# A change to a kernel

A Trainium2 kernel in raw Bass. Each change is traced through the code before it is run; then its result is given, and at the end why.

## The inputs

From the reference program:

~~~python
D_MODEL = 1024
BATCH = 1
SEQ = 256
DEPTH = 1
HEAD_DIM = 64
N_HEADS_FOX = 8
N_HEADS_DIL = 8
D_FOX = N_HEADS_FOX * HEAD_DIM
D_DIL = N_HEADS_DIL * HEAD_DIM
D_MIX = D_FOX + D_DIL
D_PROJ = 3 * D_FOX + 3 * D_DIL + N_HEADS_FOX
DIL_PATTERNS = ((128, 1), (512, 4), (2048, 16))
BLOCK = 128
ROPE_THETA = 10000.0
N_GROUPS = 4
EXPERTS_PER_GROUP = 8
N_EXPERTS = N_GROUPS * EXPERTS_PER_GROUP
TOP_K_INNER = 2
D_EXPERT = 512
EPS = 1e-6
NEG = -1e30
FORGET_BIAS_INIT = 3.0
DEPTH_2 = 2
GRID_W = 64
CTX_LEN = 256
N_DIFF_HEADS = 6
DIFF_HEAD_DIM = 64
DIFF_V_DIM = 2 * DIFF_HEAD_DIM
N_FOURIER_GROUPS = 4
FOURIER_GROUP_DIM = 64
ATTN_QK_W = N_DIFF_HEADS * 2 * DIFF_HEAD_DIM
ATTN_V_W = N_DIFF_HEADS * DIFF_V_DIM
FOURIER_W = N_FOURIER_GROUPS * FOURIER_GROUP_DIM
EVEN_IN_W = 2 * ATTN_QK_W + ATTN_V_W + FOURIER_W
EVEN_MIX_W = ATTN_V_W + FOURIER_W
CONV_K = 3
N_EXPERTS_2 = 16
EC_CAPACITY_FACTOR = 2
D_EXPERT_2 = 1024
ROPE_BASE = 10000.0
Q_BLOCK = 128
N_ODD = DEPTH_2 // 2
def setup_inputs(seed=0):
    out = dict(first_inputs(seed))
    for name, value in second_inputs(seed + 1).items():
        if name != "x":
            out[name + "_2"] = value
    return out
def setup_inputs(seed=0):
    import zlib
    import numpy as np
    out = dict(_drawn_inputs(seed))
    spreads = {}
    factors = {'q_norm_fox': 4.823,
     'k_norm_fox': 3.163,
     'q_norm_dil': 2.936,
     'k_norm_dil': 3.381,
     'out_norm_fox': 2.724,
     'out_norm_dil': 3.616,
     'b_router_group': 8.0,
     'b_router_expert': 4.656,
     'norm_mix_2': 5.848,
     'norm_ffn_2': 6.842,
     'attn_q_norm_2': 8.0,
     'attn_k_norm_2': 8.0,
     'lam_q1_2': 3.204,
     'lam_k1_2': 3.01,
     'lam_q2_2': 4.155,
     'lam_k2_2': 3.607,
     'attn_subln_2': 8.0}
    for name, (base, spread) in spreads.items():
        noise = np.random.default_rng([zlib.crc32(name.encode()), seed]).standard_normal(out[name].shape)
        drawn = base * np.exp(spread * noise) if base else spread * noise
        out[name] = __import__('jax').numpy.asarray(drawn.astype(out[name].dtype))
    for name, factor in factors.items():
        out[name] = (out[name] * factor).astype(out[name].dtype)
    return out
~~~

## The kernel

This version passes the check below. Parts that the changes do not touch are left out, as marked.

~~~python
from contextlib import ExitStack
import numpy as np
import concourse.bass as bass
from concourse import mybir
F32 = mybir.dt.float32
I32 = mybir.dt.int32
ALU = mybir.AluOpType
ACT = mybir.ActivationFunctionType
AX = mybir.AxisListType
P = 128
S = 256
T = S // P
D = 1024
KD = D // P
NC = 512
HD = 64
EPS = 1e-6
NEG = -1e30
SLOTS = 6
C = 32
E1, E2 = 32, 16
GE = 4
G1 = 4
PC = 7
ARENA = 12288
HEAD = 8192
UPPER = 4096
# ... lines 28 to 34 stand in the diff
class Mixture:
    def __init__(self, steps, ne, nf, nd, arrived, done, first, done0, k0, scale, shift, gate, fresh, stage):
        self.stage, self.lent = stage, LENT[stage]
        self.guests = GUESTS if stage == 1 else {}
# ... lines 39 to 41 left out
        self.first, self.done0, self.k0 = first, done0, k0
# ... lines 43 to 45 left out
def rope_tables(ang, half):
    sign = np.where((np.arange(HD) // half) % 2 == 0, -1.0, 1.0)
    return np.cos(ang), np.sin(ang) * sign
def constants():
    p = np.arange(P)
    blocks = lambda a: a.reshape(T, P, -1).transpose(1, 0, 2).reshape(P, -1)
    q, k = np.arange(S)[:, None], np.arange(S)[None, :]
    d = q - k
    causal = np.where(d >= 0, 0.0, NEG)
    count = sum(((d >= 0) & (d % r == 0) & (d // r <= P)).astype(np.float64) for r in (1, 4, 16))
    dilated = np.where(count > 0, np.log(np.maximum(count, 1.0)), NEG)
    pos = np.arange(S, dtype=np.float32)
    inv = (1.0 / (np.float32(10000.0) ** (np.arange(0, HD, 2, dtype=np.float32) / np.float32(HD)))).astype(np.float32)
    a1 = pos[:, None] * inv[None, :]
    cos1, sin1 = rope_tables(np.concatenate([a1, a1], 1), HD // 2)
    nf = HD // 4
    inv2 = (np.float32(10000.0) ** (-np.arange(nf, dtype=np.float32) / np.float32(nf))).astype(np.float32)
    ar = np.floor(pos / HD).astype(np.float32)[:, None] * inv2
    ac = (pos % HD).astype(np.float32)[:, None] * inv2
    cos2, sin2 = rope_tables(np.concatenate([ar, ar, ac, ac], 1), nf)
    ws = 2 * np.pi * ((np.arange(S)[:, None] * np.arange(S)) % S) / S
    wd = 2 * np.pi * ((np.arange(HD)[:, None] * np.arange(HD)) % HD) / HD
    two = np.eye(2)
# ... lines 69 to 75 stand in the diff
        "chan": np.concatenate([np.kron(two, np.cos(wd)), np.kron(two, np.sin(wd))], 1),
        "dftc": blocks(np.cos(ws) / np.sqrt(S * HD)), "dfts": blocks(-np.sin(ws) / np.sqrt(S * HD)),
    }
    at, cols = {}, 0
    for name, a in parts.items():
        at[name] = (cols, a.shape[1])
        cols += a.shape[1]
    return at, np.concatenate([a.astype(np.float32) for a in parts.values()], 1)
CONST_AT, CONST = constants()
COLS = ["norm_mix", "norm_ffn", "out_norm", "norm_mix0", "norm_mix1", "norm_ffn0", "norm_ffn1", "subln", "c", "c_ctx",
        "b00", "b01", "b03", "b04", "b10", "b11", "b13", "b14", "conv0", "conv1", "conv2", "b_forget"]
ROWS = ["q_fox", "k_fox", "q_dil", "k_dil", "q_att", "k_att", "lam_q1", "lam_k1", "lam_q2", "lam_k2", "b_router"]
ROW_W = [HD] * 10 + [G1 + E1]
ROW_AT = dict(zip(ROWS, np.cumsum([0] + ROW_W[:-1]).tolist()))
# ... lines 90 to 99 left out
    items, at = [], {}
# ... lines 101 to 104 left out
        at[stage, n] = len(items)
# ... lines 106 to 112 left out
    after = [[], [(0, 0)], [], [(0, 1)], [(1, 0), (1, 1)], [(3, 0), (3, 1)]]
# ... lines 114 to 126 left out
    after = [[], [(2, 0)], [(2, 1), (4, 0)], [(4, 1)], [(5, 0), (5, 1)], [(6, 0), (6, 1), (7, 0), (7, 1)]]
# ... lines 128 to 135 left out
    after = [[(8, 0), (8, 1)], [(9, 0)], [(9, 1), (10, 0)], [(10, 1), (11, 0), (11, 1)], [], []]
# ... lines 137 to 146 left out
def transformer_blocks(nc, x, ctx_in, w_in, w_out, w_gate, w_up, w_down, ada_w, ada_b, attn_w_in, attn_w_out,
                       conv_w_in, conv_w_out, moe_w_gate, moe_w_up, moe_w_down, router, const_in, cols_in, rows_in, out):
    items, ITEM = plan_items()
    stack = ExitStack()
    with stack:
        def sb(name, shape, dt=F32):
            return stack.enter_context(nc.sbuf_tensor(name, shape, dt))
        def sem(name):
            return stack.enter_context(nc.semaphore(name))
        bank = [stack.enter_context(nc.psum_tensor(f"bank{i}", [P, NC], F32)) for i in range(8)]
        ring_all = sb("ring", [P, SLOTS, KD, NC])
        ring = [ring_all[:, i, :, :] for i in range(SLOTS)]
        n_const = CONST.shape[1]
        room = sb("room", [P, n_const + D + sum(ROW_W)])
        cb, ada_acc, rows = room[:, 0:n_const], room[:, n_const:n_const + D], room[:, n_const + D:]
        cols = sb("cols", [P, len(COLS), KD])
        router_sb = sb("router_sb", [P, KD, G1 + E1 + 2 * E2 + 8])
        low = sb("low", [P, 2 * T * D])
        xn = low[:, 0:T * D].rearrange("p (t d) -> p t d", d=D)
        hT = low[:, T * D:].rearrange("p (k s) -> p k s", s=S)
        h = sb("h", [P, T, D])
        gate_rows = sb("gate_rows", [P, 2, 2, D])
        gate_strips = sb("gate_strips", [P, QW])
# ... lines 170 to 178 stand in the diff
        arena_at = [0]
        def carve(*shape, at=None):
            n = int(np.prod(shape))
            if at is not None:
# ... lines 183 to 191 left out
        def const(name):
            a, n = CONST_AT[name]
            return cb[:, a:a + n]
        def row(name, n=HD):
            return rows[:, ROW_AT[name]:ROW_AT[name] + n]
        def col(name):
            return cols[:, COLS.index(name), :]
        ident = const("ident")
# ... lines 200 to 226 left out
        first_loaded, const_loaded, ctx_loaded, half_loaded = (sem(n + "_loaded") for n in ("first", "const", "ctx", "half"))
# ... lines 228 to 230 left out
        def dve_step(ins):
            chain_at["dve"] += 1
            ins.then_inc(dve_chain, 1)
            nc.vector.wait_ge(dve_chain, chain_at["dve"])
# ... lines 235 to 258 left out
        def norm_act(j, src, i, ready):
# ... lines 260 to 264 left out
            nc.scalar.activation(dst[:, 0, :], src[:, 0, :], ACT.Square, scale=float(D) ** -0.5, accum_out=ss[:, 0:1]).then_inc(sq_done[0], 1)
# ... lines 266 to 269 left out
        def norm_dve(j, src, i, ready):
# ... lines 271 to 275 left out
            nc.vector.tensor_tensor_reduce(out=dst[:, 1, :], in0=src[:, 1, :], in1=src[:, 1, :], scale=1.0 / D, scalar=EPS,
                                           op0=ALU.mult, op1=ALU.add, accum_out=ss[:, 1:2]).then_inc(sq_done[1], 1)
# ... lines 278 to 292 left out
        def keep_pe(n, b=0):
            for _ in range(n):
                nc.tensor.matmul(IDLE[b][:, 0:P], some, some, start=True, stop=True)
# ... lines 296 to 312 left out
        def tr_act(i, t, dst, scale, shift, banks=TR):
            nc.scalar.wait_ge(tr_done, 4 * i + 2 * t + 1)
            for k in range(4):
                bias = zero_col[:, 0:1] if shift is None else shift[:, k:k + 1]
# ... lines 317 to 319 left out
        def tr_dve(i, t, dst, scale, shift, banks=TR):
            nc.vector.wait_ge(tr_done, 4 * i + 2 * t + 2)
            for k in range(4, KD):
                bias = zero_col[:, 0:1] if shift is None else shift[:, k:k + 1]
# ... lines 324 to 369 left out
                    last = nc.tensor.matmul(banks[0][32 * j:32 * j + 32, 0:QW], const("ones")[:, 0:C], acc[:, j * QW:(j + 1) * QW],
                                            start=True, stop=True)
            elif sec % 6 == G_M:
                for n in range(2):
                    last = nc.tensor.matmul(banks[n][:, :], const("ones"), acc[:, n * NC:(n + 1) * NC], start=True, stop=True)
# ... lines 375 to 378 left out
        def ada_use_dve(j, banks):
# ... lines 380 to 387 left out
            if sec == G_M:
# ... lines 389 to 391 left out
                dve.tensor_tensor(g[:, NC:D], g[:, NC:D], banks[1][:, :], ALU.add).then_inc(ada_used, 1)
# ... lines 393 to 404 left out
        def heads(name, units, sq, qn, tmp, first_ready, banks):
# ... lines 406 to 479 left out
            def gain_dve(u):
# ... lines 481 to 489 left out
                dve.tensor_tensor(view(qn[:, q % 2, 0:n]), view(banks[u % NB][:, 0:n]),
                                  r8.unsqueeze(2).broadcast_to([P, nh, HD]), ALU.mult).then_inc(qns, 1)
# ... lines 492 to 499 left out
                if un["rope"]:
                    dve.wait_ge(qgs, q + 1)
                    dve.tensor_tensor(view(qn[:, q % 2, 0:n]), view(sq[:, q % 2, 0:n]),
                                      un["rope"][0].unsqueeze(1).broadcast_to([P, nh, HD]), ALU.mult).then_inc(cosd, 1)
            def rot_pool(u):
# ... lines 505 to 508 left out
                _, sin, half = un["rope"]
# ... lines 510 to 601 left out
        sp_pr_pt = carve(6 * S)
# ... lines 603 to 636 left out
        def lambda_act():
            nc.scalar.wait_ge(lam_steps, 1)
            nc.scalar.activation(small[:, 12:14], small[:, 12:14], ACT.Exp).then_inc(lam_steps, 1)
# ... lines 640 to 653 left out
        def forget_sum_pe():
            nc.tensor.wait_ge(forget_steps, FG_COPIED)
            nc.tensor.matmul(FG, const("stack")[:, C - 8:C], fs, start=True, stop=True).then_inc(forget_steps, 1)
# ... lines 657 to 660 left out
        def forget_act():
            nc.scalar.wait_ge(forget_steps, FG_Z)
            nc.scalar.activation(fa[0:8, :], fa[0:8, :], ACT.Exp, scale=-1.0).then_inc(forget_steps, 1)
            nc.scalar.wait_ge(forget_steps, FG_EXP)
            nc.scalar.activation(fa[0:8, :], fa[0:8, :], ACT.Ln, bias=const("ones")[0:8, 0:1]).then_inc(forget_steps, 1)
# ... lines 666 to 686 left out
        def bias_dve(n):
            nc.vector.wait_ge(cb_mm, n + 1)
            for t in range(T):
                w = P * (t + 1)
                nc.vector.tensor_tensor((bias1 if t else bias0)[:, 2 * n:2 * n + 2, :],
                                        TR[n % 2][:, :].rearrange("p (h k) -> p h k", k=S)[:, :, 0:w],
                                        const(f"causal{t}").unsqueeze(1).broadcast_to([P, 2, w]), ALU.add).then_inc(cb_done, 1)
# ... lines 694 to 711 left out
        def max_dve(u):
# ... lines 713 to 720 left out
            bias = const(f"dilated{t}") if br else (bias1 if t else bias0)[:, hd, :]
            nc.vector.tensor_tensor_reduce(out=sp[:, u % 2, 0:w], in0=bank[2 + u % 2][:, 0:w], in1=bias, scale=-1.0, scalar=3e38,
                                           op0=ALU.add, op1=ALU.min, accum_out=negm[:, u:u + 1]).then_inc(at_m, 1)
        def exp_act(u):
# ... lines 725 to 729 left out
            nc.scalar.activation(pr[:, u % 2, 0:w], sp[:, u % 2, 0:w], ACT.Exp, bias=negm[:, u:u + 1], scale=-1.0,
                                 accum_out=lsum[:, u:u + 1]).then_inc(at_e, 1)
# ... lines 732 to 760 left out
        def out1_dve(g):
            dve = nc.vector
            t, br, _ = att1[8 * g]
            rl = small[:, 96:104]
            dve.wait_ge(at_v, 8 * (g + 1))
            dve.wait_ge(at_e, 8 * (g + 1))
            dve_step(nc.vector.reciprocal(rl, lsum[:, 8 * g:8 * g + 8]))
            nc.vector.tensor_tensor(h[:, t, br * NC:(br + 1) * NC].rearrange("p (h d) -> p h d", d=HD),
                                    bank[5][:, :].rearrange("p (h d) -> p h d", d=HD),
                                    rl.unsqueeze(2).broadcast_to([P, 8, HD]), ALU.mult).then_inc(at_o, 1)
        def out1_act(g):
            t, br, _ = att1[8 * g]
# ... lines 773 to 775 left out
            nc.scalar.activation(sq_junk[:, :], h[:, t, br * NC:(br + 1) * NC], ACT.Square,
                                 accum_out=small[:, 104 + g:105 + g]).then_inc(at_q, 1)
        out1_root = {}
        def out1_sum_dve(g):
            nc.vector.wait_ge(at_q, g + 1)
            sums_added(small[:, 104 + g:105 + g], NC)
            out1_root[g] = chain_at["sums"]
        def out1_norm_dve(g):
            t, br, _ = att1[8 * g]
            sl = h[:, t, br * NC:(br + 1) * NC]
            nc.vector.wait_ge(roots_done, out1_root[g])
            nc.vector.tensor_scalar(sl, sl, small[:, 108 + g:109 + g], float(NC) ** 0.5, ALU.mult, ALU.mult).then_inc(at_n, 1)
        def out1_pool(g):
# ... lines 789 to 805 stand in the diff
            return bank[4 if g == 3 and k >= 2 else 7][:, k * P:(k + 1) * P]
        def turn_out1_pe(g):
            pe = nc.tensor
            t, br, _ = att1[8 * g]
# ... lines 810 to 815 left out
            for k in range(4):
                last = nc.tensor.transpose(turned_out1(g, k), h[:, t, br * NC + k * P:br * NC + (k + 1) * P], ident)
            last.then_inc(on_tr, 1)
        def put_out1_act(g):
            t, br, _ = att1[8 * g]
            nc.scalar.wait_ge(on_tr, g + 1)
            for k in range(2 if g == 3 else 4):
                last = nc.scalar.activation(hT[:, 4 * br + k, t * P:(t + 1) * P], turned_out1(g, k), ACT.Identity,
                                            bias=zero_col[:, 0:1], scale=on_cols[:, 4 * br + k:4 * br + k + 1])
            last.then_inc(on_act, 1)
        def put_out1_dve(g):
            if g < 3:
                return
            t, br, _ = att1[8 * g]
# ... lines 830 to 895 left out
        def unit_gain_dve(n):
# ... lines 897 to 903 left out
            v.tensor_tensor(per_head(csq), per_head(ck[n]), row("k_att").unsqueeze(1).broadcast_to([P, 8, HD]), ALU.mult).then_inc(cu_gained, 1)
# ... lines 905 to 914 left out
        def ctx_load_act():
# ... lines 916 to 920 left out
            nc.scalar.dma_start(rows[:, c:c + 2 * HD], rows_in[:, c:c + 2 * HD].broadcast_to([P, 2 * HD])).then_inc(ctx_loaded, 16)
        def ctx_square_act():
            nc.scalar.wait_ge(ctx_loaded, 64)
            for t in range(T):
                nc.scalar.activation(ctx_junk, ctx_rows[t], ACT.Square, scale=float(D) ** -0.5, accum_out=ctx_ss[:, t:t + 1]).then_inc(ctx_sq, 1)
# ... lines 926 to 937 left out
        def ctx_turn_pe(t, e):
# ... lines 939 to 941 left out
            for b in range(2):
                for k in range(4 * b, 4 * b + 4):
                    last = nc.tensor.transpose(CT[b][:, (k % 4) * P:(k % 4 + 1) * P], ctx_rows[t][:, k::KD], ident)
                last.then_inc(ctx_tr, 1)
        def ctx_put_act(t):
# ... lines 947 to 949 left out
            for k in range(4):
                last = nc.scalar.activation(ctxT[:, k, t * P:(t + 1) * P], CT[0][:, k * P:(k + 1) * P], ACT.Identity,
                                            bias=mod_ctx[:, 0, k:k + 1], scale=mod_ctx[:, 1, k:k + 1])
# ... lines 953 to 964 left out
        def attend1(s):
# ... lines 966 to 970 left out
                yield "values", s - 3
            g, at = divmod(s - 10, 8)
            if g >= 0 and at < 3:
# ... lines 974 to 981 stand in the diff
            yield "proj", (0, 0, 4)
            yield "proj", (1, 0, 4)
            for u in range(6):
                yield "proj", (u, 4 if u < 2 else 0, KD)
                yield "sum", u
                if u:
                    yield "ada_add", 1
# ... lines 989 to 992 left out
                yield "ada_add", ADDS_EARLY[u] - (1 if u else 0)
                if u >= 2:
                    yield "tr", u - 2
            for u in range(6, 12):
# ... lines 997 to 1005 left out
                yield "ada_add", 2 if u < 8 else 1
                if u == 11:
                    yield "bias", 0
                    yield "bias", 1
                yield "proj", (u, 3, 6)
                yield from attend1(s + 1)
                yield "ada_add", 1 if u < 10 else 2
                if u > 6:
                    yield "tr", u - 1
                if u == 11:
                    yield "bias", 2
                    yield "bias", 3
# ... lines 1018 to 1020 left out
                yield "ada_add", 1
# ... lines 1022 to 1025 left out
            yield "out_norm", 3
            yield "turn_out", 3
            yield "out_mm", (0, 1, 0)
        def block1_pe():
# ... lines 1030 to 1039 stand in the diff
                elif what == "forget":
                    if i == 0:
                        forget_strips_pe()
                    elif i == 1:
# ... lines 1044 to 1053 left out
                elif what == "bias":
# ... lines 1055 to 1068 left out
        def load_gate_act(l):
            nc.scalar.dma_start(gate_rows[:, 1, 0, :], ada_b[l:l + 1, G_M * D:(G_M + 1) * D].broadcast_to([P, D])).then_inc(gate_loaded[l][0], 16)
        def load_strips_act(l):
            for j in range(4):
                at = G_F * D + j * QW
# ... lines 1074 to 1085 stand in the diff
                nc.scalar.activation(condT[:, :, c], col(name), ACT.Silu).then_inc(cond_done, 1)
            act.wait_ge(const_loaded, 48)
            lambda_act()
            for what, i in steps1():
# ... lines 1090 to 1103 left out
                    copy_act(i)
                elif what == "out":
                    out1_act(i)
                elif what == "turn_out":
# ... lines 1108 to 1114 stand in the diff
            for name in ("k_fox", "k_dil"):
                dve_step(nc.vector.tensor_scalar(row(name), row(name), float(HD) ** 0.5, None, ALU.mult))
            lambda_dve()
            w1 = router_sb[:, :, 0:G1 + E1]
            dve_step(nc.vector.tensor_tensor(w1, w1, col("norm_ffn").unsqueeze(2).broadcast_to([P, KD, G1 + E1]), ALU.mult))
            for what, i in steps1():
# ... lines 1121 to 1133 left out
                elif what == "ada_add":
# ... lines 1135 to 1137 left out
                elif what == "bias":
# ... lines 1139 to 1163 left out
        act_s = carve(KD, C)
        z_s = carve(QW)
        scaled = carve(T, GE * C)
        wselT = carve(2, S)
        assert arena_at[0] <= UPPER
        r_temps = [carve(T, E1, at=UPPER - 2 * S + n * T * E1) for n in range(6)]
        logits = carve(T, G1 + E1)
# ... lines 1171 to 1174 left out
        rankm, comb = (room[:, spare + n * T * E1:spare + (n + 1) * T * E1].rearrange("p (t e) -> p t e", e=E1) for n in range(2))
        assert spare + 2 * T * E1 <= n_const + D + ROW_AT["b_router"]
# ... lines 1177 to 1180 left out
        lg_mm, rt_act, rt_dve, rk_mm = sem("logits_mm"), sem("route_act"), sem("route_dve"), sem("rank_mm")
# ... lines 1182 to 1187 left out
        LG = [bank[1], bank[0]]
        shift_row = router_sb[:, 0, E2:2 * E2]
        def logits_pe(m, c0, n, banks):
            pe, i = nc.tensor, 2 * m + 1
# ... lines 1192 to 1199 stand in the diff
                    nc.tensor.matmul(LG[0][:, P:P + n], const("ones"), shift_row, start=True, stop=True)
                for k in range(KD):
                    last = nc.tensor.matmul(LG[t][:, 0:n], hT[:, k, t * P:(t + 1) * P], router_sb[:, k, c0:c0 + n],
                                            start=(k == 0), stop=(k == KD - 1))
                last.then_inc(lg_mm, 1)
# ... lines 1205 to 1212 stand in the diff
                nc.vector.wait_ge(norm_roots[t], 2 * m + 2)
                ins = nc.vector.scalar_tensor_tensor(logits[:, t, 0:n], LG[t][:, 0:n], rs[:, t:t + 1], extra, ALU.mult, ALU.add)
                dve_step(ins)
        def router_dve(l):
            v = nc.vector
            w = router_sb[:, :, G1 + E1 + l * E2:G1 + E1 + (l + 1) * E2]
            spent = router_sb[:, :, 0:E2]
            v.wait_ge(ada_used, job_at[6 * l + SC_F, 0] + 1)
            dve_step(v.tensor_tensor(spent, w, mod[:, l, 2, :].unsqueeze(2).broadcast_to([P, KD, E2]), ALU.mult))
            dve_step(v.tensor_reduce(shift_row, spent.rearrange("p k e -> p e k"), AX.X, ALU.add))
# ... lines 1223 to 1286 stand in the diff
        aff = r_temps[0][:, :, 0:E2]
        workT, maskT, slotT = (xgT[0:E2, 2 * n:2 * n + 2, :].rearrange("p a b -> p (a b)") for n in range(3))
# ... lines 1289 to 1331 stand in the diff
        kind1, kind2 = ([sem(f"{kind}_{n}") for n in STEPS] for kind in ("m1", "m2"))
        y_closed = sem("y_closed")
        GU = [bank[0], bank[1]]
        SUMS, WT = bank[2], bank[3]
        XG = [bank[0], bank[1], bank[2], bank[3]]
# ... lines 1337 to 1354 left out
        for stage in (2, 3):
            at = ITEM["moe", stage - 1]
            for i in range(6 * E2):
# ... lines 1358 to 1394 left out
        def gather_act(M, k, g, r):
            for kk in range(0, KD, 2):
                nc.scalar.wait_ge(M.gathered, nth_group(M, KD * g + kk + 1, KD, r, k))
                bias = zero_col[:, 0:1] if M.shift is None else M.shift[:, kk:kk + 1]
                nc.scalar.activation(xgT[:, gathered_at(M, g) + kk, :], XG[kk % 4][:, 0:GE * C], ACT.Identity, bias=bias,
                                     scale=M.scale[:, kk:kk + 1]).then_inc(M.xg_act, 1)
        def gather_dve(M, k, g, r):
            v = nc.vector
            for kk in range(1, KD, 2):
                v.wait_ge(M.gathered, nth_group(M, KD * g + kk + 1, KD, r, k))
                bias = zero_col[:, 0:1] if M.shift is None else M.shift[:, kk:kk + 1]
                v.tensor_scalar(xgT[:, gathered_at(M, g) + kk, :], XG[kk % 4][:, 0:GE * C], M.scale[:, kk:kk + 1], bias,
                                ALU.mult, ALU.add).then_inc(M.xg_dve, 1)
        def select_dve(M, k, g, r, looped):
# ... lines 1409 to 1420 left out
            iota = const("iota").unsqueeze(1).unsqueeze(1).broadcast_to([P, T, GE, C])
            rank = rank.unsqueeze(3).broadcast_to([P, T, GE, C])
            v.tensor_tensor(four(scaled[:, :, :]), iota, rank, ALU.is_equal).then_inc(M.sel, 1)
            v.wait_ge(M.sel, nth_group(M, 2 * g + 1, 2, r, k))
            v.tensor_tensor(scaled[:, :, :], scaled[:, :, :], rs.unsqueeze(2).broadcast_to([P, T, GE * C]), ALU.mult).then_inc(M.sel, 1)
            v.tensor_tensor(four(wsel[:, b, :]), iota, rank, ALU.is_equal).then_inc(M.wsel, 1)
# ... lines 1427 to 1500 left out
        def down_pe(M, k, e, r):
# ... lines 1502 to 1506 left out
            for part in range(M.nd):
# ... lines 1508 to 1510 left out
                w = wait_moe_item(pe, M, i, r, k).rearrange("p (k n) -> p k n", n=D)
# ... lines 1512 to 1529 left out
        def back_pe(M, k, e, r):
# ... lines 1531 to 1533 left out
            for n, order in enumerate((((0, 0), (0, 2), (1, 1), (1, 3)), ((0, 1), (0, 3), (1, 0), (1, 2)))):
                if n:
                    pe.wait_ge(M.y, nth(M, 8 * e + 4, 8, r, k))
                for t, j in order:
                    rows_, at = slice(32 * j, 32 * j + 32), (j % 2) * QW
                    nc.tensor.matmul(Y[2 * t + j // 2][:, at:at + QW], wselT[rows_, e % 2, t * P:(t + 1) * P], z_s[rows_, :],
                                     start=(n == 0 and e == 0 and M.fresh), stop=(n == 1 and e == M.ne - 1 and M.gate is not None)).then_inc(M.y, 1)
# ... lines 1541 to 1574 left out
        def turn_act_dve(M, k, e, r):
            nc.vector.wait_ge(M.act, nth(M, e + 1, 1, r, k))
            nc.vector.transpose(act_s[:, 0:M.w // C, :].rearrange("p k c -> p (k c)"), silu_s[:, 0:M.w]).then_inc(M.a_turned, 1)
# ... lines 1578 to 1698 left out
        def pass_pool(M, k):
# ... lines 1700 to 1702 left out
            with pool.Fori(0, LOOPS) as r:
                for g in (2, 3):
# ... lines 1705 to 1708 left out
                    nc.gpsimd.tensor_copy(cm_g[:, b, :], comb[:, :, bass.ds(at, GE)]).then_inc(M.staged, 1)
        def load_expert(M, k, e, r, looped, src, free):
            def put(i, rows_):
# ... lines 1712 to 1714 left out
                if i in M.lent:
                    n = M.lent[i]
                    nc.sync.dma_start(lent[n].rearrange("p (k n) -> p k n", n=rows_.shape[2]), rows_).then_inc(lent_arrived[n], 16)
                    return
                slot = ring_place(M, i) % SLOTS
                nc.sync.dma_start(ring[slot][:, :, :].rearrange("p a b -> p (a b)").rearrange("p (k n) -> p k n", n=rows_.shape[2]),
                                  rows_).then_inc(M.arrived[slot], 16)
            def put_pair(i, rows_):
# ... lines 1723 to 1725 left out
                slots = ring_all[:, at % SLOTS:at % SLOTS + 2, :, :].rearrange("p s a b -> p (s a b)")
                nc.sync.dma_start(slots.rearrange("p (k n) -> p k n", n=rows_.shape[2]), rows_).then_inc(arrived[at % SLOTS], 16)
# ... lines 1728 to 1777 left out
        MX = Mixture(kind1, E1, 1, 1, [sem(f"more_arrived{i}") for i in range(SLOTS)], sem("more_item_done"), 0, 0, 1, col("norm_ffn"), None,
# ... lines 1779 to 1783 left out
        def more_passes(eng, passes, hint, one_pass, at_end=None):
            name = f"more_passes_{eng.engine.name}"
            eng.br_lt(passes, 1, on_true=name + "_none", on_false=name).branch_hint(hint)
            with nc.body(name, valid_engines=[eng.engine]):
                with eng.Fori(0, passes) as p:
                    one_pass(p)
                if at_end:
                    eng.wait_ge(MX.done, (passes * (MX.per * E1)))
# ... lines 1792 to 1794 left out
        def more_dve(p):
            nc.vector.tensor_scalar(rankm[:, :, :], rankm[:, :, :], -float(C), None, ALU.add).then_inc(shifted, 1)
# ... lines 1797 to 1928 left out
        def max2_dve(u):
            for m in range(2):
                w = 2 * u + m
                nc.vector.wait_ge(a2_s, w + 1)
                nc.vector.tensor_reduce(negm2[:, w:w + 1], bank[2 + m][:, :], AX.X, ALU.max, negate=True).then_inc(a2_m, 1)
        def exp2_act(u):
            for m in range(2):
# ... lines 1936 to 1939 left out
                nc.scalar.activation(pr2[w % 4], bank[2 + m][:, :], ACT.Exp, bias=negm2[:, w:w + 1],
                                     accum_out=lsum2[:, w:w + 1]).then_inc(a2_e, 1)
# ... lines 1942 to 1995 left out
        def out2_sum_dve(g):
            v = nc.vector
            _, nh = out2_rows(g)
# ... lines 1999 to 2009 left out
        def out2_norm_dve(g):
# ... lines 2011 to 2013 left out
            nc.vector.tensor_tensor(o, o, small[:, 216:216 + nh].unsqueeze(2).broadcast_to([P, nh, DV]), ALU.mult).then_inc(a2_o, 1)
# ... lines 2015 to 2338 left out
        def _(sp):
            for t in range(T):
                sp.dma_start(xn[:, t, :], x[0, t * P:(t + 1) * P, :]).then_inc(rows_moved[t], 16)
            sp.dma_start(cols[:, :, :], cols_in.rearrange("p (n k) -> p n k", k=KD)).then_inc(first_loaded, 16)
            sp.dma_start(ident, const_in[:, 0:P]).then_inc(first_loaded, 16)
            for half, landed in enumerate((half_loaded, arrived[0])):
                of = slice(4 * half, 4 * half + 4)
                first = w_in[0][:, items[0][1]:items[0][1] + NC].rearrange("(p k) n -> p k n", p=P)
                sp.dma_start(ring[0][:, of, :], first[:, of, :]).then_inc(landed, 16)
            sp.dma_start(router_sb[:, :, :], router.rearrange("(p k) n -> p k n", k=KD)).then_inc(const_loaded, 16)
            sp.dma_start(rows[:, :], rows_in.broadcast_to([P, sum(ROW_W)])).then_inc(const_loaded, 16)
# ... lines 2350 to 2362 left out
                sp.wait_ge(M2[1].y_added, 4 + 2 * (t + 1))
                sp.dma_start(out[0, t * P:(t + 1) * P, :], xn[:, t, :]).then_inc(rows_moved[t], 16)
            for t in range(T):
                sp.wait_ge(rows_moved[t], 32)
# ... lines 2367 to 2373 stand in the diff
            pass_pool(M1, 0)
            ctx_root_pool()
            for n in range(T):
# ... lines 2377 to 2383 left out
        def _(act):
# ... lines 2385 to 2402 left out
        def _(dve):
# ... lines 2404 to 2424 left out
        def _(pe):
# ... lines 2426 to 2478 left out
~~~

## The check

Each version is built for the chip and then run in the instruction-level simulator with its race detector on. The run must end, and the outputs must be finite and agree with the reference within bounds. A version can fail by a data race, a semaphore race, a deadlock, NaN or inf, wrong values, a read of memory that it has not written, or a refusal by the build. The simulator fills memory that was never written with NaN and refuses most reads of bytes that still belong to an earlier tile.

## Change 1, to the kernel above

~~~diff
--- before.py
+++ after.py
@@ -28,7 +28,7 @@
 QW = D // 4
 LENT = {0: {}, 1: {4: "room", 5: "arena", 6: "upper", 9: "gate_rows", 10: "low"},
         2: {4: "arena", 5: "upper", 6: "room", 9: "gate_rows", 10: "low"}, 3: {4: "upper", 5: "arena", 6: "room", 9: "gate_rows", 10: "low"}}
-FILL = (20, 5, 5, 25, 9, 22, 12, 7, 4, 9, 4)
+FILL = (8, 5, 5, 25, 25, 22, 12, 7, 4, 9)
 CTX_LOAD, CTX_TURN, UNITS, UNIT_TURN = 20, {21: 0, 22: 1}, {24: 0, 28: 1}, {25: 0, 26: 1}
 PAIRED = (4, 14)
 LAM_INIT = 0.8 - 0.6
@@ -69,7 +69,7 @@
     parts = {
         "ident": np.eye(P), "before": p[:, None] < p[None, :], "ones": np.ones((P, P)),
         "stack": p[:, None] % C == np.arange(C)[None, :],
-        "iota": np.repeat(np.arange(C)[None, :], P, 0),
+        "iota": np.repeat(1 + np.arange(C)[None, :], P, 0),
         "causal0": causal[:P, :P], "causal1": causal[P:, :],
         "dilated0": dilated[:P, :P], "dilated1": dilated[P:, :],
         "cos1": blocks(cos1), "sin1": blocks(sin1), "cos2": blocks(cos2), "sin2": blocks(sin2),
@@ -170,9 +170,8 @@
         mod = sb("mod", [P, 2, 4, KD])
         mod_ctx = sb("mod_ctx", [P, 2, KD])
         condT = sb("condT", [P, KD, 2])
-        columns = sb("columns", [P, 9 + KD + 1 + 1])
+        columns = sb("columns", [P, 9 + KD + 1])
         zero_col, minus_half, on_cols = columns[:, 0:1], columns[:, 1:9], columns[:, 9:10 + KD]
-        one_cell = columns[0:1, 10 + KD:11 + KD]
         small = sb("small", [P, 224])
         flag = sb("flag", [P, 1], I32)
         arena = sb("arena", [P, ARENA])
@@ -789,17 +788,20 @@
             root_pool(small[:, 108 + g:109 + g], small[:, 104 + g:105 + g])
         on_tr, on_act, on_dve = sem("on_tr"), sem("on_act"), sem("on_dve")
         on_steps = sem("on_loaded_and_turned")
-        on_row = sp_pr_pt[0:1, 0:D + P]
+        on_rows = sp_pr_pt[0:KD + 1, 0:P]
         sub_col = on_cols[:, KD:KD + 1]
+        def gain_rows_load_act():
+            a = COLS.index("out_norm") * KD
+            nc.scalar.dma_start(on_rows[0:KD, :].rearrange("k (q a) -> k q a", a=KD),
+                                cols_in[:, a:a + KD].rearrange("(k q) a -> k q a", k=KD)).then_inc(on_steps, 16)
+            a = COLS.index("subln") * KD
+            nc.scalar.dma_start(on_rows[KD:KD + 1, :].rearrange("k (q a) -> k q a", a=KD),
+                                cols_in[0:P // KD, a:a + KD].unsqueeze(0)).then_inc(on_steps, 16)
         def gain_cols_pe():
-            nc.tensor.wait_ge(on_steps, 16)
-            for k in range(KD + 1):
-                if k == KD:
-                    nc.tensor.wait_ge(first_loaded, 48)
-                last = nc.tensor.matmul(bank[3][:, k:k + 1], on_row[:, k * P:(k + 1) * P], one_cell, start=True, stop=True)
-            last.then_inc(on_steps, 1)
+            nc.tensor.wait_ge(on_steps, 32)
+            nc.tensor.matmul(bank[3][:, 0:KD + 1], on_rows, ident[0:KD + 1, 0:KD + 1], start=True, stop=True).then_inc(on_steps, 1)
         def gain_cols_dve():
-            nc.vector.wait_ge(on_steps, 17)
+            nc.vector.wait_ge(on_steps, 33)
             dve_step(nc.vector.tensor_copy(on_cols[:, :], bank[3][:, 0:KD + 1]))
             nc.vector.tensor_scalar(sub_col, sub_col, (1.0 - LAM_INIT) * float(2 * HD) ** 0.5, None, ALU.mult)
         def turned_out1(g, k):
@@ -974,8 +976,9 @@
                 yield ("out", "out_sum", "out_norm")[at], g
             for step in AFTER1.get(s, ()):
                 yield step
-            if 18 <= s < 24:
-                yield "ada_add", 1
+            if s in ADDS_LATE:
+                yield "ada_add", ADDS_LATE[s]
+        ADDS_LATE = {18: 1, 19: 3, 20: 2}
         ADDS_EARLY = (1, 2, 2, 2, 3, 2)
         def steps1():
             yield "strips", 0
@@ -1030,10 +1033,9 @@
             pe = nc.tensor
             pe.wait_ge(setup_done, 1)
             keep_pe(FILL[4])
-            gain_cols_pe()
-            keep_pe(FILL[10])
             tr_pe(0, 0, xn_ready(0, 0), AB)
             tr_pe(0, 1, xn_ready(0, 1), own=True)
+            gain_cols_pe()
             for what, i in steps1():
                 if what == "proj":
                     h1["proj_pe"](*i)
@@ -1074,12 +1076,9 @@
                 nc.scalar.dma_start(gate_strips[32 * j:32 * j + 32, :], ada_b[l:l + 1, at:at + QW].broadcast_to([C, QW])).then_inc(gate_loaded[l][1], 16)
         def block1_act():
             act = nc.scalar
-            a = COLS.index("out_norm") * KD
-            act.dma_start(on_row[:, 0:D].rearrange("o (p k) -> o p k", k=KD), cols_in[:, a:a + KD].unsqueeze(0)).then_inc(on_steps, 16)
-            a = COLS.index("subln") * KD
-            act.dma_start(on_row[:, D:D + P].rearrange("o (p k) -> o p k", k=KD), cols_in[0:P // KD, a:a + KD].unsqueeze(0)).then_inc(first_loaded, 16)
+            gain_rows_load_act()
             norm_act(0, xn, 0, [(rows_moved[0], 16)])
-            act.wait_ge(first_loaded, 48)
+            act.wait_ge(first_loaded, 32)
             tr_act(0, 0, hT, col("norm_mix"), None, AB)
             tr_act(0, 1, hT, col("norm_mix"), None)
             for c, name in enumerate(("c", "c_ctx")):
@@ -1108,7 +1107,7 @@
                     put_out1_act(i)
         def block1_dve():
             norm_dve(0, xn, 0, [(rows_moved[1], 16)])
-            nc.vector.wait_ge(first_loaded, 48)
+            nc.vector.wait_ge(first_loaded, 32)
             tr_dve(0, 0, hT, col("norm_mix"), None, AB)
             tr_dve(0, 1, hT, col("norm_mix"), None)
             nc.vector.wait_ge(const_loaded, 48)
@@ -1192,8 +1191,7 @@
             for t in range(T):
                 if t:
                     tr_pe(i, t, out_ready(m, t), banks)
-                    if m == 1:
-                        keep_pe(FILL[7])
+                    keep_pe(FILL[7])
                 for s_, v in hT_ready(i, t):
                     pe.wait_ge(s_, v)
                 if m and t == 0:
@@ -1205,8 +1203,8 @@
         def logits_act(i, banks):
             for t in range(T):
                 raw_act(i, t, banks)
-        def logits_dve(m, n, extra):
-            for t in range(T):
+        def logits_dve(m, n, extra, only=None):
+            for t in range(T) if only is None else (only,):
                 nc.vector.wait_ge(lg_mm, 2 * m + t + 1)
                 if m and t == 0:
                     dve_step(nc.vector.tensor_copy(extra, LG[0][:, P:P + n]))
@@ -1223,64 +1221,66 @@
             dve_step(v.tensor_tensor(w, w, mod[:, l, 3, :].unsqueeze(2).broadcast_to([P, KD, E2]), ALU.mult))
         def bc(a, *shape):
             return a.broadcast_to([P, *shape])
-        def first_max_dve(z, iota, n, best, eq, idx):
+        TAKEN, UNLIKE = 1e30, 2e30
+        eq_g, pen_g, zg = r_temps[0][:, :, 0:G1], r_temps[0][:, :, G1:2 * G1], r_temps[0][:, :, 2 * G1:3 * G1]
+        first8, pair8 = r_temps[4][:, :, 0:8], r_temps[4][:, :, 8:16]
+        zrest, zexp, zsel, taken = r_temps[1], r_temps[2], r_temps[3], r_temps[5]
+        gmax, gidx, gsum, nbest, esum, gtop = (small[:, 120 + 2 * n:122 + 2 * n] for n in range(6))
+        def route1_tile_dve(t):
             v = nc.vector
-            dve_step(v.tensor_reduce(best, z, AX.X, ALU.max))
-            dve_step(v.tensor_tensor(eq, z, bc(best.unsqueeze(2), T, n), ALU.is_equal))
-            dve_step(v.scalar_tensor_tensor(eq, eq, -64.0, bc(iota.unsqueeze(1), T, n), ALU.mult, ALU.add))
-            dve_step(v.tensor_reduce(idx, eq, AX.X, ALU.min))
-            dve_step(v.tensor_tensor(eq, eq, bc(idx.unsqueeze(2), T, n), ALU.is_equal))
-        one_g, one_a, one_b = r_temps[0][:, :, 0:G1], r_temps[1], r_temps[2]
-        zsel, zg, taken = r_temps[3], r_temps[4][:, :, 0:G1], r_temps[5][:, :, :]
-        gmax, gidx, gsum, best1, best2, eidx, ediff, gtop = (small[:, 120 + 2 * n:122 + 2 * n] for n in range(8))
-        gpen = r_temps[4][:, :, 8:8 + G1]
+            z, of = logits[:, t, 0:G1], slice(t, t + 1)
+            logits_dve(0, G1 + E1, row("b_router", G1 + E1), t)
+            v.tensor_reduce(gmax[:, of], z, AX.X, ALU.max, negate=True).then_inc(rt_dve, 1)
+            v.wait_ge(rt_dve, 3 * t + 1)
+            dve_step(v.tensor_scalar(eq_g[:, t, :], z, gmax[:, of], 0.0, ALU.add, ALU.is_equal))
+            dve_step(v.scalar_tensor_tensor(eq_g[:, t, :], eq_g[:, t, :], -64.0, const("iota")[:, 0:G1], ALU.mult, ALU.add))
+            dve_step(v.tensor_reduce(gidx[:, of], eq_g[:, t, :], AX.X, ALU.min))
+            dve_step(v.tensor_scalar(pen_g[:, t, :], eq_g[:, t, :], gidx[:, of], NEG, ALU.not_equal, ALU.mult))
+            dve_step(v.tensor_tensor(zsel[:, t, :].rearrange("p (g e) -> p g e", g=G1), logits[:, t, G1:].rearrange("p (g e) -> p g e", g=G1),
+                                     pen_g[:, t, :].unsqueeze(2).broadcast_to([P, G1, E1 // G1]), ALU.add))
+            dve_step(v.max(first8[:, t, :], zsel[:, t, :]))
+            v.tensor_scalar(nbest[:, of], first8[:, t, 0:1], -1.0, None, ALU.mult).then_inc(rt_dve, 1)
+            dve_step(v.tensor_copy(pair8[:, t, 0:2], first8[:, t, 0:2]))
+            dve_step(v.match_replace(zrest[:, t, :], pair8[:, t, :], zsel[:, t, :], TAKEN))
+            v.tensor_scalar(taken[:, t, :], zrest[:, t, :], TAKEN, None, ALU.is_equal).then_inc(rt_dve, 1)
         def route1_dve():
             v = nc.vector
-            logits_dve(0, G1 + E1, row("b_router", G1 + E1))
-            iota = const("iota")
-            first_max_dve(logits[:, :, 0:G1], iota[:, 0:G1], G1, gmax, one_g, gidx)
-            v.tensor_tensor(zg, logits[:, :, 0:G1], bc(gmax.unsqueeze(2), T, G1), ALU.subtract).then_inc(rt_dve, 1)
-            dve_step(v.tensor_scalar(gpen, one_g, -NEG, NEG, ALU.mult, ALU.add))
-            dve_step(v.tensor_tensor(zsel[:, :, :].rearrange("p t (g e) -> p t g e", g=G1),
-                                     logits[:, :, G1:].rearrange("p t (g e) -> p t g e", g=G1),
-                                     gpen.unsqueeze(3).broadcast_to([P, T, G1, E1 // G1]), ALU.add))
-            first_max_dve(zsel[:, :, :], iota, E1, best1, one_a[:, :, :], eidx)
-            dve_step(v.scalar_tensor_tensor(zsel[:, :, :], one_a[:, :, :], 2 * NEG, zsel[:, :, :], ALU.mult, ALU.add))
-            first_max_dve(zsel[:, :, :], iota, E1, best2, one_b[:, :, :], eidx)
-            v.tensor_tensor(taken, one_a[:, :, :], one_b[:, :, :], ALU.add).then_inc(rt_dve, 1)
-            v.tensor_tensor(ediff, best2, best1, ALU.subtract).then_inc(rt_dve, 1)
-            v.wait_ge(rt_act, 2)
-            dve_step(v.tensor_reduce(gsum, zg, AX.X, ALU.add))
-            dve_step(v.scalar_tensor_tensor(gsum, ediff, 1.0, gsum, ALU.add, ALU.mult))
-            dve_step(v.reciprocal(gtop, gsum))
-            dve_step(v.tensor_tensor(ediff, ediff, gtop, ALU.mult))
-            dve_step(v.tensor_tensor(comb[:, :, :], one_a[:, :, :], bc(gtop.unsqueeze(2), T, E1), ALU.mult))
-            dve_step(v.tensor_tensor(zsel[:, :, :], one_b[:, :, :], bc(ediff.unsqueeze(2), T, E1), ALU.mult))
-            dve_step(v.tensor_tensor(comb[:, :, :], comb[:, :, :], zsel[:, :, :], ALU.add))
+            dve_step(v.memset(pair8, UNLIKE))
+            for t in range(T):
+                route1_tile_dve(t)
+            v.wait_ge(rt_dve, 6)
+            v.wait_ge(rt_act, 4)
+            dve_step(v.tensor_tensor(comb[:, :, :], taken[:, :, :], zexp[:, :, :], ALU.mult))
+            dve_step(v.tensor_reduce(esum, comb[:, :, :], AX.X, ALU.add))
+            dve_step(v.tensor_tensor(esum, esum, gsum, ALU.mult))
+            dve_step(v.reciprocal(gtop, esum))
+            dve_step(v.tensor_tensor(comb[:, :, :], comb[:, :, :], bc(gtop.unsqueeze(2), T, E1), ALU.mult))
             v.wait_ge(rk_mm, 1)
-            dve_step(v.tensor_tensor(zsel[:, :, :], bank[1][:, 0:T * E1].rearrange("p (t e) -> p t e", t=T), taken, ALU.mult))
-            dve_step(v.scalar_tensor_tensor(rankm[:, :, :], zsel[:, :, :], -1.0, taken, ALU.add, ALU.add))
             v.tensor_reduce(small[:, 140:141], bank[1][:, T * E1:(T + 1) * E1], AX.X, ALU.max).then_inc(rt_dve, 1)
+            dve_step(v.scalar_tensor_tensor(rankm[:, :, :], bank[1][:, 0:T * E1].rearrange("p (t e) -> p t e", t=T), 1.0, taken[:, :, :],
+                                            ALU.add, ALU.mult))
         def flag_dve():
             v = nc.vector
             iota = const("iota")
-            v.wait_ge(rt_dve, 4)
-            dve_step(v.tensor_scalar(small[:, 144:144 + PC], iota[:, 1:1 + PC], float(C), small[:, 140:141], ALU.mult, ALU.is_lt))
+            v.wait_ge(rt_dve, 7)
+            dve_step(v.tensor_scalar(small[:, 144:144 + PC], iota[:, 0:PC], float(C), small[:, 140:141], ALU.mult, ALU.is_lt))
             dve_step(v.tensor_reduce(small[:, 141:142], small[:, 144:144 + PC], AX.X, ALU.add))
             v.tensor_copy(flag[:, :], small[:, 141:142]).then_inc(flag_done, 1)
         def route1_act():
-            nc.scalar.wait_ge(rt_dve, 1)
-            nc.scalar.activation(zg, zg, ACT.Exp).then_inc(rt_act, 1)
-            nc.scalar.wait_ge(rt_dve, 3)
-            nc.scalar.activation(ediff, ediff, ACT.Exp).then_inc(rt_act, 1)
+            for t in range(T):
+                nc.scalar.wait_ge(rt_dve, 3 * t + 1)
+                nc.scalar.activation(zg[:, t, :], logits[:, t, 0:G1], ACT.Exp, bias=gmax[:, t:t + 1], accum_out=gsum[:, t:t + 1]).then_inc(rt_act, 1)
+                nc.scalar.wait_ge(rt_dve, 3 * t + 2)
+                nc.scalar.activation(zexp[:, t, :], zsel[:, t, :], ACT.Exp, bias=nbest[:, t:t + 1]).then_inc(rt_act, 1)
         def rank_pe():
-            keep_pe(FILL[0])
-            nc.tensor.wait_ge(rt_dve, 2)
             R = bank[1]
+            nc.tensor.wait_ge(rt_dve, 3)
             nc.tensor.matmul(R[:, 0:E1], const("before"), taken[:, 0, :], start=True, stop=True)
             nc.tensor.matmul(R[:, E1:2 * E1], const("ones"), taken[:, 0, :], start=True, stop=False)
+            nc.tensor.matmul(R[:, 2 * E1:3 * E1], const("ones"), taken[:, 0, :], start=True, stop=False)
+            keep_pe(FILL[0])
+            nc.tensor.wait_ge(rt_dve, 6)
             nc.tensor.matmul(R[:, E1:2 * E1], const("before"), taken[:, 1, :], start=False, stop=True)
-            nc.tensor.matmul(R[:, 2 * E1:3 * E1], const("ones"), taken[:, 0, :], start=True, stop=False)
             nc.tensor.matmul(R[:, 2 * E1:3 * E1], const("ones"), taken[:, 1, :], start=False, stop=True).then_inc(rk_mm, 1)
             keep_pe(FILL[1])
         CAP = 2 * S // E2
@@ -1289,43 +1289,46 @@
         best8 = xgT[0:E2, 6, 0:8]
         onesT = xgT[0:E2, 8:10, :].rearrange("p a b -> p (a b)")
         aff_steps = sem("aff_steps")
-        AF_Z, AF_EXP, AF_COMB, AF_TURNED, AF_SLOT, AF_BACK = range(1, 7)
+        AF_Z, AF_EXP, AF_COMB, AF_TURNED, AF_MASK, AF_SLOT, AF_BACK = range(1, 8)
         def route2_dve(l):
             v = nc.vector
             logits_dve(1 + l, E2, router_sb[:, 1, E2:2 * E2])
             z = logits[:, :, 0:E2]
             dve_step(v.tensor_reduce(gmax, z, AX.X, ALU.max))
             v.tensor_tensor(aff, z, bc(gmax.unsqueeze(2), T, E2), ALU.subtract).then_inc(aff_steps, 1)
-            v.wait_ge(aff_steps, 6 * l + AF_EXP)
+            v.wait_ge(aff_steps, 7 * l + AF_EXP)
             dve_step(v.tensor_reduce(gsum, aff, AX.X, ALU.add))
             dve_step(v.reciprocal(gtop, gsum))
             v.tensor_tensor(comb[:, :, 0:E2], aff, bc(gtop.unsqueeze(2), T, E2), ALU.mult).then_inc(aff_steps, 1)
             dve_step(v.memset(onesT, 1.0))
-            v.wait_ge(aff_steps, 6 * l + AF_TURNED)
+            v.wait_ge(aff_steps, 7 * l + AF_TURNED)
             left = bank[1][0:E2, 0:S]
             for n in range(CAP // 8):
                 dve_step(v.max(best8, left))
                 dve_step(v.match_replace(workT, best8, left, -1.0))
                 left = workT
-            dve_step(v.tensor_scalar(maskT, workT, 0.0, None, ALU.is_lt))
-            dve_step(v.tensor_tensor_scan(slotT, onesT, maskT, 0.0, ALU.mult, ALU.add))
-            v.tensor_tensor(slotT, slotT, maskT, ALU.mult).then_inc(aff_steps, 1)
-            v.wait_ge(aff_steps, 6 * l + AF_BACK)
-            dve_step(v.tensor_scalar(rankm[:, :, 0:E2], bank[2][:, 0:T * E2].rearrange("p (t e) -> p t e", t=T), -1.0, None, ALU.add))
+            v.tensor_scalar(maskT, workT, 0.0, None, ALU.is_lt).then_inc(aff_steps, 1)
+            v.wait_ge(aff_steps, 7 * l + AF_MASK)
+            v.tensor_tensor_scan(slotT, onesT, maskT, 0.0, ALU.mult, ALU.add).then_inc(aff_steps, 1)
+            v.wait_ge(aff_steps, 7 * l + AF_BACK)
+            slots, chosen = (bank[2][:, n * T * E2:(n + 1) * T * E2].rearrange("p (t e) -> p t e", t=T) for n in range(2))
+            dve_step(v.tensor_tensor(rankm[:, :, 0:E2], slots, chosen, ALU.mult))
         def route2_act(l):
-            nc.scalar.wait_ge(aff_steps, 6 * l + AF_Z)
+            nc.scalar.wait_ge(aff_steps, 7 * l + AF_Z)
             nc.scalar.activation(aff, aff, ACT.Exp).then_inc(aff_steps, 1)
         def route2_pe(l):
             pe = nc.tensor
             keep_pe(FILL[2], 1)
-            pe.wait_ge(aff_steps, 6 * l + AF_COMB)
+            pe.wait_ge(aff_steps, 7 * l + AF_COMB)
             for t in range(T):
                 last = nc.tensor.transpose(bank[1][0:E2, t * P:(t + 1) * P], comb[:, t, 0:E2], ident)
             last.then_inc(aff_steps, 1)
             keep_pe(FILL[3], 1)
-            pe.wait_ge(aff_steps, 6 * l + AF_SLOT)
-            for t in range(T):
-                last = nc.tensor.transpose(bank[2][:, t * E2:(t + 1) * E2], slotT[:, t * P:(t + 1) * P], ident[0:E2, 0:E2])
+            for n, (rows_, step) in enumerate(((maskT, AF_MASK), (slotT, AF_SLOT))):
+                pe.wait_ge(aff_steps, 7 * l + step)
+                for t in range(T):
+                    at = ((1 - n) * T + t) * E2
+                    last = nc.tensor.transpose(bank[2][:, at:at + E2], rows_[:, t * P:(t + 1) * P], ident[0:E2, 0:E2])
             last.then_inc(aff_steps, 1)
         STEPS = ("sel", "wsel", "staged", "gathered", "xg_act", "xg_dve", "g_act", "u_dve", "turned", "silu", "act",
                  "a_turned", "z", "w_turned", "wT", "y", "y_added")
@@ -2367,7 +2370,6 @@
         @block.gpsimd
         def _(pool):
             nc.gpsimd.memset(zero_col[:, :], 0.0)
-            nc.gpsimd.memset(one_cell, 1.0)
             nc.gpsimd.memset(minus_half[:, :], -0.5).then_inc(setup_done, 1)
             block1_pool()
             norm_pool(1)
~~~

### Trace

1. The hunks in order.
- `FILL`: ten entries, with [0] 20→8 and [4] 9→25; entry 10 goes.
- `iota`: now 1..32.
- `columns`: one column narrower; `one_cell` goes, with its memset.
- Gains: `on_rows` is 9 partitions × 128 columns. Two DMAs add 32 to `on_steps`, one matmul writes `bank[3][:, 0:9]`, and the waits are 32 and 33.
- `ADDS_LATE`: {18:1, 19:3, 20:2} replaces one add in each of six steps.
- `gain_cols_pe` moves behind both `tr_pe` calls. The `first_loaded` waits go 48→32.
- `keep_pe(FILL[7])` now runs for every m.
- `logits_dve` gets `only`.
- Router 1: per tile, with `max`/`match_replace`, new `rt_dve` and `rt_act` counts, and a reordered `rank_pe` on bank 1.
- Router 2: seven steps, with mask and slots both transposed into bank 2 and multiplied from there.

2. Do the gain rows hold the same numbers? The DMA puts `cols_in[16k+q, a]` at row k, element 8q+a. The old flat row held it at p·8+a with p=16k+q, which is 128k+8q+a. Slice k of that row is the new row k. The matmul gives out[j,k] = on_rows[k,j]. The `subln` row (16×8 = 128 values) is row 8. The layout holds.

3. Semaphore counts: two DMAs of 16 give `on_steps` 32, and only their full sum passes `wait_ge(on_steps, 32)`. The matmul makes it 33. On `first_loaded`, `cols` and `ident` now give 32, and the printed ACT and DVE waits match.

4. Removed wait: the old PE ran `wait_ge(first_loaded, 48)` before `tr_pe(0, 0, ...)`, and that also covered `ident`. The new PE shows `setup_done` only before the transposes. Whether `tr_pe` or `xn_ready` waits for `ident` stands in left-out lines. This stays open and carries no verdict.

5. Adds: 18..23 with 1 each is 6, and 1+3+2 is 6. The total agrees.

6. `iota` users. `select_dve` compares it with `rank`, and `rankm` is now (before-count + 1)·taken, so slots run from 1 and 0 means not taken. `more_dve` subtracts 32, so 33..64 become 1..32 and the others fall to 0 or below. `flag_dve` moves from `iota[:, 1:1+PC]` to `iota[:, 0:PC]`, which is 1..7 both times. These agree.

7. Router 1, t=0. `gmax` is the negated maximum and brings `rt_dve` to 1. `z + gmax == 0` marks the maxima, −64 plus iota picks the first, and `not_equal` times NEG penalises the other groups. `first8` is taken, `nbest` makes the count 2, and `taken` makes it 3. For t=1 the waits are 4 and 5 and the end is 6. ACT makes four `rt_act` increments and DVE waits for 4.
   `pair8` holds the two best and six values of 2e30 that match nothing, so `match_replace` marks two entries, ties included. `zexp` sums over taken to 1+exp(diff), and times `gsum` that is the old denominator. Inside `r_temps[0]`, `eq_g`, `pen_g` and `zg` take 0:4, 4:8 and 8:12. No overlap appears.

8. Can `rank_pe` write bank 1 too early? `LG[0]` is bank 1. Tile 0's logits are read before `rt_dve` reaches 3, and `wait_ge(rt_dve, 3)` precedes the first matmul. Tile 1's logits lie in bank 0. That ordering is closed.

9. What do the written bits do in the new order? All outputs cover 128 partitions of bank 1.
   - (a) `R[:, 0:32]`, `start=True`.
   - (b) `R[:, 32:64]`, ones × taken0, `start=True, stop=False`: bits of 32:64 set, data = tile 0's counts.
   - (c) `R[:, 64:96]`, ones × taken0, `start=True, stop=False`.
   - (d) `R[:, 32:64]`, before × taken1, `start=False`.
   - (e) `R[:, 64:96]`, ones × taken1, `start=False`.
   The Trainium skill's PSUM page says that a matmul which opens a group clears the bits of the whole 2 KiB bank in the quadrants it writes, and that a later matmul without the flag overwrites where the bit is clear. So (c) clears the bits that (b) set. Then (d) finds them clear and overwrites: columns 32:64 hold before × taken1 alone. (e) still finds (c)'s bits set and adds, so the totals are right.

10. Did the old order have this? It ran ones × taken0, then before × taken1 into 32:64, and opened 64:96 only afterwards. The first group was closed before the clear, so the fault is new. `back_pe` relies on the same rule: for e=0, j=0 starts, and j=1 in the other half of the bank does not start, expecting the overwrite.

11. Effect with numbers. Suppose expert 5 has 6 tokens in tile 0 and 4 in tile 1. Tile 1 should get slots 7..10 and gets 1..4. In `select_dve` slot 1 is then equal for a token of each tile, so the gather sums two tokens and both get the output of that sum. Every expert chosen in both tiles is hit. The values are finite.

12. Router 2. The mask's transposes go to bank 2 columns 32..63 and the slots' to 0..31. The steps are Z 1, EXP 2, COMB 3, TURNED 4, MASK 5, SLOT 6, BACK 7, seven increments for each l, and the waits use 7·l. The count holds.

13. Operand legality: `v.tensor_tensor(rankm[:, :, 0:E2], slots, chosen, ALU.mult)` takes both `slots` and `chosen` from `bank[2]`. The Trainium skill's PSUM page allows a VectorE instruction one PSUM tensor input at most; the second reads as zeros with no error. `rankm` would be 0 everywhere, no iota value in 1..32 would match, and both mixtures of the second model would add nothing. That is wrong values again. Whether the builder refuses it is not shown.

14. `keep_pe(FILL[7])` for m=0 and m=2 writes `IDLE[0]` while transposes may still be unread. `IDLE` and the `banks` arguments stand in left-out lines, so nothing is concluded.

15. Weighing. The `rank_pe` fault holds on every schedule and rests on printed lines: tile 1's ranks lose tile 0's counts. The two-PSUM-input multiply also leads to finite wrong numbers, with a build refusal as the lesser alternative. The `ident` order is only possible. The forecast is that the run ends and the outputs differ from the reference.

Verdict before the run: it gives wrong values (chance of passing: 4 in 100).

### Result

The version was refused by the build.

~~~text
AssertionError: tensor_tensor: in0 and in1 cannot both be in PSUM; an instruction reads at most one non-scalar input from PSUM (copy one to SBUF first)
  line 2478, in kernel: transformer_blocks(nc, *args, out)
  line 2404, in transformer_blocks: @block.vector
  line 2417, in _: route2_dve(0)
  line 1315, in route2_dve: dve_step(v.tensor_tensor(rankm[:, :, 0:E2], slots, chosen, ALU.mult))
~~~

## Trying a fix

Step 13 found it: in0 and in1 are `slots` and `chosen`, both in `bank[2]`, at line 1315 through `route2_dve(0)`. One must pass through SBUF; `rankm` can hold it. Step 9's bit clear and step 4's likely missing `ident` wait are mended too.

~~~diff
--- before.py
+++ after.py
@@ -1034,4 +1034,5 @@
             pe.wait_ge(setup_done, 1)
             keep_pe(FILL[4])
+            pe.wait_ge(first_loaded, 32)
             tr_pe(0, 0, xn_ready(0, 0), AB)
             tr_pe(0, 1, xn_ready(0, 1), own=True)
@@ -1278,5 +1279,5 @@
             nc.tensor.matmul(R[:, 0:E1], const("before"), taken[:, 0, :], start=True, stop=True)
             nc.tensor.matmul(R[:, E1:2 * E1], const("ones"), taken[:, 0, :], start=True, stop=False)
-            nc.tensor.matmul(R[:, 2 * E1:3 * E1], const("ones"), taken[:, 0, :], start=True, stop=False)
+            nc.tensor.matmul(R[:, 2 * E1:3 * E1], const("ones"), taken[:, 0, :], start=False, stop=False)
             keep_pe(FILL[0])
             nc.tensor.wait_ge(rt_dve, 6)
@@ -1313,5 +1314,6 @@
             v.wait_ge(aff_steps, 7 * l + AF_BACK)
             slots, chosen = (bank[2][:, n * T * E2:(n + 1) * T * E2].rearrange("p (t e) -> p t e", t=T) for n in range(2))
-            dve_step(v.tensor_tensor(rankm[:, :, 0:E2], slots, chosen, ALU.mult))
+            dve_step(v.tensor_copy(rankm[:, :, 0:E2], chosen))
+            dve_step(v.tensor_tensor(rankm[:, :, 0:E2], slots, rankm[:, :, 0:E2], ALU.mult))
         def route2_act(l):
             nc.scalar.wait_ge(aff_steps, 7 * l + AF_Z)
~~~

The multiply then reads one PSUM input, and `dve_step` orders the copy before it. Columns 64:96 open with clear bits, so their first matmul overwrites and the bits of 32:64 survive. The new wait asks for 32, which `cols` and `ident` supply. Left-out lines may still hide an arena overlap from the early `pair8` memset or the earlier tile work; that risk is smaller than the chance of a pass. Chance of passing: 77 in 100.

The patched version stopped with an error in the simulator.

~~~text
RuntimeError: I-6616: start=False matmul into bank1 outside an open accumulation group in that PSUM bank (none started, already stopped, or the data belongs to another group): missing start=True?
~~~

### A second try, on top of the first

The build refusal is gone, so the first cause held; the first try's patch for step 9 fell short. The message names `bank1`, the bank of `R`, and a `start=False` matmul outside an open group there. The likely matmul is the last: the `before` product of tile 1 carries `stop=True` and closes the bank's group, and the `ones` product of tile 1 into columns 64:96 follows with `start=False`. The change set this off by moving the opening of 64:96 in front of that stop. A repair must let each group close before the next opens. Putting the opening of 64:96, with `start=True`, behind that stop does this whichever matmul raised the error, and no open group loses its bits. The other two matmuls of tile 0 stay early.

~~~diff
--- before.py
+++ after.py
@@ -1279,8 +1279,8 @@
             nc.tensor.matmul(R[:, 0:E1], const("before"), taken[:, 0, :], start=True, stop=True)
             nc.tensor.matmul(R[:, E1:2 * E1], const("ones"), taken[:, 0, :], start=True, stop=False)
-            nc.tensor.matmul(R[:, 2 * E1:3 * E1], const("ones"), taken[:, 0, :], start=False, stop=False)
             keep_pe(FILL[0])
             nc.tensor.wait_ge(rt_dve, 6)
             nc.tensor.matmul(R[:, E1:2 * E1], const("before"), taken[:, 1, :], start=False, stop=True)
+            nc.tensor.matmul(R[:, 2 * E1:3 * E1], const("ones"), taken[:, 0, :], start=True, stop=False)
             nc.tensor.matmul(R[:, 2 * E1:3 * E1], const("ones"), taken[:, 1, :], start=False, stop=True).then_inc(rk_mm, 1)
             keep_pe(FILL[1])
~~~

The five matmuls regain the order in bank 1 that the passing kernel had: 32:64 is opened, added to and stopped before 64:96 opens. The clear by the last opening removes bits only, and the finished counts stay. `rk_mm` still follows the last matmul. `keep_pe(FILL[0])` now falls inside the open group, and its bank is likely another one. Code behind this point, router 2 above all, has not been run yet and may hide a second fault. Chance of passing: 82 in 100.

The patched version passed the check.

The run confirms that the patched version builds and agrees with the reference; it was not run on a chip. The patch cures both faults and gives up the early start of one tile 0 matmul. `pe.wait_ge(first_loaded, 32)` guessed at left-out lines, was not tested alone and may be more order than needed. "A repair must let each group close before the next opens" is too strong: the two column ranges could also share one group, opened by one `start=True` and stopped only at the last matmul, as the halves of a bank do in `back_pe`. That form was not run here.

## Why change 1 failed

The Trainium skill's PSUM page gives the rule: a VectorE instruction takes at most one tensor input from PSUM. Before the change the last step was a `tensor_scalar` on `bank[2]` with the constant -1.0, because `slotT` had already been multiplied by `maskT` in SBUF.

Bank 1 held a second fault. By the same page, a matmul with `start=True` clears the bits of the whole bank in the quadrants it writes, so opening columns 64:96 takes the bits that the unfinished group in 32:64 needs. The simulator adds a rule of its own, as the message puts it: these `start=False` matmuls must fall inside an open group of that bank. The first try met the page's rule and broke the simulator's, likely at the `ones` product of tile 1, behind the stop of `before` × `taken[:, 1, :]`. The old order met both, since 32:64 was finished before 64:96 opened.

On a chip. The build refuses this version, so no program exists and nothing reaches a chip.

The trace in hindsight. Step 13 quoted the right line and the right rule, then followed the program into a run, with `rankm` all zero, and left the refusal open. Step 15 ranked it as "the lesser alternative". The tiles are PSUM tensors by declaration (`nc.psum_tensor(f"bank{i}"...)`), so both memories are known when the instruction is built. A refusal also comes before any value, so it had to be ranked first.

Steps 9 to 11 agree with the PSUM page, but the wrong ranks were never run. They also passed over the stop flag: (d) carries `stop=True` and (e) follows with `start=False`, which the simulator likely refuses, so even behind the build the forecast of wrong values was doubtful. Step 10's remark on `back_pe` holds for t=0 only: for t=1 the printed order starts with j=1, and j=0 is the one that does not start.

Step 4 left the `ident` order open. The patched version adds a wait there, and no run shows whether it was needed. The counts in steps 3, 5 and 12 are right. Step 6 says that after `more_dve` all ranks outside 33..64 fall to 0 or below. That is false for ranks above 64: they stay above 32 and match no iota value either, so its conclusion that the uses agree stands.

To carry over. When a change gives a VectorE instruction new operands, check the memory of its tensor inputs: at most one may be in PSUM, and neither pointer scalars nor the inputs of the `MATCH_VALUE_LOAD` pairs (`match_replace` here) count. Where two tensor inputs are PSUM tensors by declaration, rank a build refusal ahead of any fault in the values. When matmuls of one bank are reordered, follow both the bits that each `start=True` clears and the group that each `stop=True` closes.
